# A change to a kernel

A Trainium2 kernel in Tile. Each change is traced through the code before it is run; then its result is given, and at the end why.

## The inputs

From the reference program:

~~~python
D_MODEL = 1024
BATCH = 1
SEQ = 256
DEPTH = 2
RET_HEADS = 4
RET_DK = 64
RET_DV = 128
RET_CHUNK = 128
ROPE_BASE = 10000.0
POOL_GROUPS = 4
POOL_DIM = 128
POOL_WINDOWS = (2, 4, 8, 16)
GDN_HEADS = 4
GDN_DK = 128
GDN_DV = 128
GDN_CONV = 4
GDN_CHUNK = 64
BRANCH_W = 512
N_BRANCH = 3
MOE_GROUPS = 4
MOE_EXPERTS_PER_GROUP = 4
MOE_TOP_K = 2
MOE_HIDDEN = 512
N_EXPERTS = MOE_GROUPS * MOE_EXPERTS_PER_GROUP
DEEPNORM_ALPHA = (2 * DEPTH) ** 0.25
DEEPNORM_BETA = (8 * DEPTH) ** -0.25
LN_EPS = 1e-5
RMS_EPS = 1e-6
IN_SIZES = (RET_HEADS * RET_DK, RET_HEADS * RET_DK, RET_HEADS * RET_DV, RET_HEADS * RET_DV,
            POOL_GROUPS * POOL_DIM,
            GDN_HEADS * GDN_DK, GDN_HEADS * GDN_DK, GDN_HEADS * GDN_DV, GDN_HEADS * GDN_DV,
            GDN_HEADS, GDN_HEADS,
            N_BRANCH * D_MODEL)
IN_COLS = sum(IN_SIZES)
kernel_name = "hybrid_retention_pool_gdn_hiermoe_deepnorm"
~~~

The reference program's inputs, by name, type and shape:

~~~text
x: float32 [1, 256, 1024]
w_in: float32 [2, 1024, 7176]
pool_w: float32 [2, 4, 128, 128]
pool_scale: float32 [2, 512]
conv_w: float32 [2, 4, 1536]
A_log: float32 [2, 4]
dt_bias: float32 [2, 4]
gdn_norm_w: float32 [2, 128]
w_branch: float32 [2, 3, 512, 1024]
w_out: float32 [2, 1024, 1024]
ln1_g: float32 [2, 1024]
ln1_b: float32 [2, 1024]
router_coarse_w: float32 [2, 1024, 4]
router_coarse_b: float32 [2, 4]
router_fine_w: float32 [2, 1024, 16]
router_fine_b: float32 [2, 16]
w_gate: float32 [2, 16, 1024, 512]
w_up: float32 [2, 16, 1024, 512]
w_down: float32 [2, 16, 512, 1024]
ln2_g: float32 [2, 1024]
ln2_b: float32 [2, 1024]
~~~

## The kernel

This version passes the check below. Parts that the changes do not touch are left out, as marked.

~~~python
import math
from contextlib import ExitStack
import numpy as np
import concourse.bass as bass
import concourse.tile as tile
from concourse import mybir
from concourse._compat import with_exitstack
F32 = mybir.dt.float32
F32R = mybir.dt.float32r
I32 = mybir.dt.int32
BF16 = mybir.dt.bfloat16
AF = mybir.ActivationFunctionType
ALU = mybir.AluOpType
AX = mybir.AxisListType
ET = mybir.EngineType
PSUM = bass.MemoryType.PSUM
P = 128
T = 256
D = 1024
DEPTH = 2
ALPHA = (2 * DEPTH) ** 0.25
LN_EPS = 1e-5
RMS_EPS = 1e-6
WINDOWS = (2, 4, 8, 16)
SLOTS = 32
NE = 16
BIG = 1e30
COL = {"rqk": 0, "rv": 512, "rg": 1024, "pu": 1536, "gq": 2048, "gk": 2560, "gv": 3072, "gz": 3584,
       "ba": 4096, "gate": 4104}
GROUPS = (0, 2, 1, 3)
CONST = {}
CONST_W = 0
for _n, _w in (("ident", P), ("sel8", 8), ("selr", 20), ("sel4", 4), ("tri", P), ("ones", P), ("iota", P), ("before", 80),
               ("quad", 4), ("mhalf", 16)):
    CONST[_n] = (CONST_W, _w)
    CONST_W += _w
FIRST_W = CONST["tri"][0]
# ... lines 38 to 45 left out
def make_consts():
    c = np.zeros((P, CONST_W), np.float32)
    def put(name, a):
        o, w = CONST[name]
        c[:, o:o + w] = np.asarray(a, np.float64).reshape(P, w)
# ... lines 51 to 59 left out
    put("ones", np.ones((P, P)))
    put("iota", np.broadcast_to(np.arange(1, P + 1), (P, P)))
    t = np.arange(256)[None, :]
    band = []
# ... lines 64 to 79 left out
    put("sel8", j % 32 == np.arange(8)[None, :])
    put("selr", j % 32 == np.array(list(GROUPS) + [4 + 4 * g + f for g in GROUPS for f in range(4)])[None, :])
    put("sel4", j == 32 * np.arange(4)[None, :])
    return c
@with_exitstack
def trunk(ctx: ExitStack, tc: tile.TileContext, x, w_in, pool_w, pool_scale, conv_w, A_log, dt_bias, gdn_norm_w,
# ... lines 86 to 89 left out
    cpool = ctx.enter_context(tc.tile_pool(name="cpool", bufs=1))
    pool = ctx.enter_context(tc.tile_pool(name="pool", bufs=1))
    pa = ctx.enter_context(tc.tile_pool(name="pa", bufs=4, space=PSUM))
    pt = ctx.enter_context(tc.tile_pool(name="pt", bufs=3, space=PSUM))
    pg_ = ctx.enter_context(tc.tile_pool(name="pg", bufs=1, space=PSUM))
    uid = [0]
    def mk(shape, tag, dt=F32, bufs=1, pool_=None):
        uid[0] += 1
        return (pool_ or pool).tile(shape, dt, tag=tag, name=f"{tag}_{uid[0]}", bufs=bufs)
    def ps_a():
        return mk([P, 512], "a", bufs=4, pool_=pa)
    turn = [0]
    def ps_t():
        turn[0] += 1
        if turn[0] > 0 and turn[0] % 4 == 0:
            return mk([P, 512], "g", bufs=1, pool_=pg_)
        return mk([P, 512], "t", bufs=3, pool_=pt)
    def ps4():
        return ps_t().rearrange("p (h i) -> p h i", h=4)
    def ps2():
        return ps_t().rearrange("p (h i) -> p h i", h=2)
    def page(tag, dt=F32, bufs=1, n=1024):
        return mk([P, n], tag, dt, bufs)
    def h4(t):
        return t.rearrange("p (h i) -> p h i", h=4)
    def bh4(t):
        return t.rearrange("p (b h i) -> p b h i", b=2, h=4)
    def dump(name, ap):
        if name in dbg:
            nc.gpsimd.dma_start(dbg[name], ap)
    def small(tag, shape, dt=F32, bufs=1):
        return mk(shape, "s_" + tag, dt, bufs)
    xt = cpool.tile([P, 2, D], F32, name="xt")
    cst = cpool.tile([P, DENSE_0], F32, name="cst")
    for b in range(2):
        nc.sync.dma_start(xt[:, b, :], x[0, b * P:(b + 1) * P, :])
        if b == 0:
            nc.sync.dma_start(cst[:, 0:FIRST_W], consts[:, 0:FIRST_W])
    R = [mk([P, 2048], f"R{i}") for i in range(5)]
    Mb = [mk([P, 2048], f"M{i}") for i in range(10)]
    T16 = mk([P, 2048], "T16")
    toks = [T16[:, 0:1024], T16[:, 1024:2048]]
    whs, wls = [], []
    def nxt(slots):
        slots.append(slots.pop(0))
        return slots[-1]
    def slots(dt):
        return [mk([P, 2048], n, dt) for n in ("X1", "X2", "W0", "W1")]
    def C(name):
        o, w = CONST[name]
        if o < DENSE_0:
            return cst[:, o:o + w]
        if o < DENSE_1:
            return Mb[8][:, o - DENSE_0:o - DENSE_0 + w]
        return Mb[9][:, o - DENSE_1:o - DENSE_1 + w]
    ident, lt, maskd, tri, ones = C("ident"), C("lt"), C("maskd"), C("tri"), C("ones")
    sel8, selr, sel4 = C("sel8"), C("selr"), C("sel4")
    mlev = C("mlev").rearrange("p (l i) -> p l i", l=6)
    iota = C("iota")
    band0 = C("band")[:, 0:1024].rearrange("p (g t) -> p g t", g=4)
    band1 = C("band")[:, 1024:1536].rearrange("p (g t) -> p g t", g=4)
# ... lines 151 to 153 left out
    chan = cpool.tile([P, 104], F32, name="chan")
    trib = cpool.tile([P, P], BF16, name="trib")
    onesb = cpool.tile([P, P], BF16, name="onesb")
    def load_prep():
        nc.sync.dma_start(cst[:, FIRST_W:], consts[:, FIRST_W:DENSE_0])
        prep = page("zs", bufs=2, n=512)
        nc.sync.dma_start(prep[0:96, 0:P], conv_w.rearrange("l i (c p) -> (l i c) p", p=P))
        nc.sync.dma_start(prep[96:104, 0:P], pool_scale.rearrange("l (g p) -> (l g) p", p=P))
        pch = ps_t()
        nc.vector.tensor_copy(trib, tri)
        nc.vector.tensor_copy(onesb, ones)
        nc.tensor.transpose(pch[:, 0:104], prep[0:104, 0:P], ident[0:104, 0:104])
        nc.vector.tensor_copy(chan, pch[:, 0:104])
    ring = list(R)
    def pieces(src, cond=None):
        r = ring.pop(0)
        ring.append(r)
        views, at = [], 0
        for piece in r if type(r) is tuple else (r,):
            k = piece.shape[1] * src.shape[1] // 2048
            views.append(piece.rearrange("p (a b) -> p a b", a=k))
            if cond is None:
                nc.sync.dma_start(views[-1], src[:, at:at + k, :])
            else:
                nc.sync.dma_start(views[-1], src[:, at:at + k, :], cond=cond)
            at += k
        return views
    def unit(src):
        return pieces(src)[0]
    def rows(ap2):
        return ap2.rearrange("(p k) c -> p k c", p=P)
    def kp(ap2):
        return ap2.rearrange("(k p) c -> p k c", p=P)
    last_pow = [None]
    def rstd_of(src_var, n, eps, tag):
        ve = small(tag + "v", [P, n])
        nc.vector.tensor_scalar_add(ve, src_var, eps)
        r = small(tag, [P, n])
        last_pow[0] = nc.gpsimd.tensor_tensor(r, ve, C("mhalf")[:, 0:n], op=ALU.pow)
        return r
    def layer_norm(b, halves, g_bc, b_bc):
        st = small("lnst", [P, 2, 6], bufs=2)
        mv = small("lnmv", [P, 2], bufs=2)
        for c in range(2):
            nc.vector.bn_stats(st[:, c, :], halves[c])
        nc.vector.bn_aggr(mv, st)
        r = rstd_of(mv[:, 1:2], 1, LN_EPS, "lnr")
        on_dve = (0, 1) if b else (0,)
        if b == 0:
            nmr = small("nmr", [P, 1])
# ... lines 204 to 215 left out
    def bcast(t, src, n):
        nc.gpsimd.dma_start(t[:, 0:n], src.to_broadcast([P, n]))
        return t[:, 0:n]
    def transpose_rows(src, b, evac):
        s = src.rearrange("p (c k) -> p k c", k=8)
        for q in range(2):
            p = ps4()
            for j in range(4):
                nc.tensor.transpose(p[:, j, :], s[:, 4 * q + j, :], ident)
            evac(p, slice(4 * q, 4 * q + 4), slice(b * P, (b + 1) * P))
    def split_evac(hi, lo):
        def f(p, ks, ts_):
            nc.scalar.copy(hi[:, ks, ts_], p)
            nc.vector.tensor_sub(lo[:, ks, ts_], p, hi[:, ks, ts_])
        return f
    def split_w(src, n=None):
        wh = nxt(whs)
        wl = nxt(wls)
        h, lo = (wh, wl) if n is None else (w.rearrange("p (k n) -> p k n", n=n) for w in (wh, wl))
        nc.scalar.copy(h, src)
        nc.vector.tensor_sub(lo, src, h)
        return wh, wl
    def mm3(acc, hi, lo, wh, wl, first, last):
        nc.tensor.matmul(acc, hi, wh, start=first, stop=False)
        nc.tensor.matmul(acc, lo, wh, start=False, stop=False)
        nc.tensor.matmul(acc, hi, wl, start=False, stop=last)
    def mh(t):
        return t[:, None, :].to_broadcast([P, 4, P])
    def flat(v):
        return v.rearrange("p a b -> p (a b)")
    tbs = [slice(0, P), slice(P, T)]
    for l in range(DEPTH):
# ... lines 248 to 253 left out
        def proj(c0):
            acc = [ps_a(), ps_a()]
            for hf in range(2):
                u = unit(rows(w_in[l])[:, 4 * hf:4 * hf + 4, c0:c0 + 512])
                for q in range(2):
                    wh, wl = split_w(flat(u[:, 2 * q:2 * q + 2, :]))
                    for kk in range(2):
                        k = 4 * hf + 2 * q + kk
                        s = slice(kk * 512, kk * 512 + 512)
                        for b in range(2):
                            mm3(acc[b], xh[:, k, tbs[b]], xl[:, k, tbs[b]], wh[:, s], wl[:, s], k == 0, k == 7)
            return acc
# ... lines 266 to 283 left out
                    def w(i):
                        c = l * 48 + i * 12 + ci * 4 + h
                        return chan[:, c:c + 1]
# ... lines 287 to 292 left out
        K = gdn_conv("gk", 1, h4(Mb[0][:, 0:1024]))
        Q = gdn_conv("gq", 0, h4(Mb[0][:, 1024:2048]))
        V = gdn_conv("gv", 2, h4(Mb[5][:, 0:1024]))
        def sm(tag, shape=None):
            return small(tag, shape or [P, 2, 4])
# ... lines 298 to 314 left out
        def bc2(t):
            return t[:, None, :].to_broadcast([P, 2, 4])
# ... lines 317 to 336 left out
        for s, src in ((0, K), (1, Q)):
# ... lines 338 to 360 left out
        U, E = bh4(Mb[1][:, 0:1024]), bh4(Mb[1][:, 1024:2048])
# ... lines 362 to 366 left out
        pg = ps_t()[:, 0:8]
# ... lines 368 to 442 left out
        WT = bh4(Mb[0][:, 0:1024])
        UU = U
# ... lines 445 to 454 left out
        GO = bh4(Mb[5][:, 0:1024])
# ... lines 456 to 496 left out
        def new_y():
            return mk([P, 4, T], "yh", F32R), mk([P, 4, T], "yl", F32R)
        def lift(r, yh, yl):
            first = mixed[0] is None
            if first:
# ... lines 502 to 509 left out
            for half in range(2):
# ... lines 511 to 517 left out
                for b in range(2):
                    if first:
                        nc.vector.tensor_tensor(mixed[b][:, s], acc[b][half], gates[b][:, s], op=ALU.mult)
                    else:
                        nc.vector.tensor_tensor(gates[b][:, s], acc[b][half], gates[b][:, s], op=ALU.mult)
                        (nc.gpsimd if r == 0 else nc.vector).tensor_add(mixed[b][:, s], mixed[b][:, s], gates[b][:, s])
        def transpose_y(src, b, yh, yl):
            p = ps4()
            for h in range(4):
                nc.tensor.transpose(p[:, h, :], src[:, h, :], ident)
            nc.scalar.copy(yh[:, :, tbs[b]], p)
            nc.vector.tensor_sub(yl[:, :, tbs[b]], p, yh[:, :, tbs[b]])
        acc = proj(COL["rqk"])
# ... lines 531 to 533 left out
        acc = proj(COL["rv"])
# ... lines 535 to 576 left out
        acc = proj(COL["rg"])
# ... lines 578 to 586 left out
        acc = proj(COL["pu"])
# ... lines 588 to 593 left out
        yh, yl = new_y()
# ... lines 595 to 614 left out
        yh, yl = new_y()
# ... lines 616 to 618 left out
        acc = proj(COL["gz"])
# ... lines 620 to 627 left out
        yh, yl = new_y()
# ... lines 629 to 638 left out
        acc = [[ps_a(), ps_a()], [ps_a(), ps_a()]]
        for u4 in range(4):
            u = unit(rows(w_out[l])[:, 2 * u4:2 * u4 + 2, :])
            ws = [split_w(u[:, kk, :]) for kk in range(2)]
            order = [(kk, b) for kk in range(2) for b in range(2)] if u4 < 3 else [(kk, b) for b in range(2) for kk in range(2)]
            for kk, b in order:
                k = 2 * u4 + kk
                wh, wl = ws[kk]
                for half in range(2):
                    s = slice(half * 512, half * 512 + 512)
                    mm3(acc[b][half], mxh[:, k, tbs[b]], mxl[:, k, tbs[b]], wh[:, s], wl[:, s], k == 0, k == 7)
        for b in range(2):
            for half in range(2):
                s = slice(half * 512, half * 512 + 512)
                nc.vector.scalar_tensor_tensor(xt[:, b, s], xt[:, b, s], ALPHA, acc[b][half], op0=ALU.mult, op1=ALU.add)
            layer_norm(b, [xt[:, b, 0:512], xt[:, b, 512:1024]], lng, lnb)
        dump(f"x1_{l}", xt)
        acc = [[ps_a(), ps_a()], [ps_a(), ps_a()]]
        aid = small("row", [P, P])
        nc.gpsimd.tensor_scalar_mul(aid, ident, ALPHA)
        def start_acc(b, half, after=None):
            with tc.issue_after(after.ins) if after else ExitStack():
                nc.tensor.matmul(acc[b][half], aid, xt[:, b, half * 512:half * 512 + 512], start=True, stop=False)
        start_acc(0, 0)
        wr = small("wsm", [P, 8, 32])
        nc.vector.memset(wr, 0.0)
        nc.gpsimd.dma_start(wr[:, :, 0:4], rows(rc_w[l]))
        nc.gpsimd.dma_start(wr[:, :, 4:20], rows(rf_w[l]))
        rbn, rb = small("rbn", [P, 20]), small("rb", [P, 20])
        nc.gpsimd.dma_start(rbn[:, 0:4], rc_b[l:l + 1, :].to_broadcast([P, 4]))
        nc.gpsimd.dma_start(rbn[:, 4:20], rf_b[l:l + 1, :].to_broadcast([P, 16]))
        for at, g in enumerate(GROUPS):
            nc.gpsimd.tensor_copy(rb[:, at:at + 1], rbn[:, g:g + 1])
            nc.gpsimd.tensor_copy(rb[:, 4 + 4 * at:8 + 4 * at], rbn[:, 4 + 4 * g:8 + 4 * g])
        X1, X2, W0, W1 = slots(F32)
        xT = X1.rearrange("p (k t) -> p k t", k=8)
        def ev32(p, ks, ts_):
            nc.scalar.copy(xT[:, ks, ts_], p)
        for b in range(2):
            transpose_rows(xt[:, b, :], b, ev32)
        p = ps_t()
        for i in range(2):
            for j in range(4):
                k = 4 * i + j
                nc.tensor.matmul(p[32 * j:32 * j + 32, 0:T], wr[:, k, :], xT[:, k, :],
                                 start=i == 0, stop=i == 1, tile_position=(0, 32 * j))
        part = page("zs", bufs=2, n=512)
        nc.vector.tensor_copy(part[:, 0:T], p[:, 0:T])
        plg = ps_t()[:, 0:40].rearrange("p (b c) -> p b c", b=2)
        for b in range(2):
            routed = nc.tensor.matmul(plg[:, b, :], part[:, tbs[b]], selr, start=True, stop=True)
        lg = small("lg", [P, 2, 20])
        nc.vector.tensor_tensor(lg, plg, rb[:, None, :].to_broadcast([P, 2, 20]), op=ALU.add)
        start_acc(0, 1, routed)
        def b4(t):
            return t[:, :, None].to_broadcast([P, 2, 4])
        lg5 = lg.rearrange("p b (g e) -> p (b g) e", g=5)
        other = lg5[:, :, None, :].to_broadcast([P, 10, 4, 4])
        own = lg5[:, :, :, None].to_broadcast([P, 10, 4, 4])
        ge, gt = (page("ul", bufs=2, n=160).rearrange("p (b x) -> p b x", b=2) for _ in range(2))
        beat = small("beat", [P, 2, 5, 4])
        nc.vector.tensor_tensor(ge.rearrange("p b (g e o) -> p (b g) e o", g=5, e=4), other, own, op=ALU.is_ge)
        nc.vector.tensor_tensor(gt.rearrange("p b (g e o) -> p (b g) e o", g=5, e=4), other, own, op=ALU.is_gt)
        nc.vector.tensor_tensor(ge, ge, C("before")[:, None, :].to_broadcast([P, 2, 80]), op=ALU.mult)
        nc.vector.tensor_tensor(ge, ge, gt, op=ALU.max)
        nc.vector.tensor_reduce(beat.rearrange("p b g e -> p (b g e)"),
                                ge.rearrange("p b (x o) -> p (b x) o", o=4), axis=AX.X, op=ALU.add)
        ohg = small("ohg", [P, 2, 4])
        nc.vector.tensor_scalar(ohg, beat[:, :, 0, :], 0.0, None, op0=ALU.is_equal)
        fine = beat[:, :, 1:5, :]
        og = ohg[:, :, :, None].to_broadcast([P, 2, 4, 4])
        sel = small("sel", [P, 2, 4, 4], BF16)
        for b in range(2):
            nc.vector.scalar_tensor_tensor(sel[:, b].rearrange("p e g -> p g e"), fine[:, b], 1.5, og[:, b],
                                           op0=ALU.is_lt, op1=ALU.mult)
        sel = sel.rearrange("p b e g -> p (b e g)")
        pp = ps_t()[:, 0:48]
        nc.tensor.matmul(pp[:, 0:32], trib, sel, start=True, stop=False)
        nc.tensor.matmul(pp[:, 16:32], onesb, sel[:, 0:16], start=False, stop=True)
        nc.tensor.matmul(pp[:, 32:48], onesb, sel[:, 0:16], start=True, stop=False)
        counted = nc.tensor.matmul(pp[:, 32:48], onesb, sel[:, 16:32], start=False, stop=True)
        start_acc(1, 0, counted)
        pos = small("pos", [P, 2, 16])
        nc.vector.scalar_tensor_tensor(pos.rearrange("p b e -> p (b e)"), pp[:, 0:32], 1.0, sel, op0=ALU.add, op1=ALU.mult)
        G2 = page("t2", bufs=2, n=512).rearrange("p (i b e s) -> p i b e s", i=2, b=2, e=4)
        gT2 = mk([P, 2, T], "t2", F32R, 2)
        def quad_slots(q):
            G = G2[:, q % 2]
            if q == 0:
                for b in range(2):
                    nc.vector.tensor_tensor(G[:, b], pos[:, b, 0:4, None].to_broadcast([P, 4, SLOTS]),
                                            iota[:, None, 0:SLOTS].to_broadcast([P, 4, SLOTS]), op=ALU.is_equal)
            else:
                for b in range(2):
                    for e in range(4):
                        nc.gpsimd.tensor_scalar(G[:, b, e, :], iota[:, 0:SLOTS], pos[:, b, 4 * q + e:4 * q + e + 1], None,
                                                op0=ALU.is_equal)
            return [G[:, b].rearrange("p e s -> p (e s)") for b in range(2)]
        xks = [xt[:, b, :].rearrange("p (c k) -> p k c", k=8) for b in range(2)]
        xgs = [X1[:, 1024 * i:1024 * i + 1024].rearrange("p (k s) -> p k s", k=8) for i in range(2)]
        def gather(dst, picks, ks, turns, at=None):
            at = ks[0] if at is None else at
            p = ps_t()
            width = dst.shape[2]
            view = p[:, 0:len(ks) * width].rearrange("p (k s) -> p k s", s=width)
            for i, k in enumerate(ks):
                for b in range(2):
                    done = nc.tensor.matmul(view[:, i, :], xks[b][:, k, :], picks[b], start=b == 0, stop=b == 1)
            if turns % 2:
                nc.vector.tensor_copy(dst[:, at:at + len(ks), :], view)
            else:
                nc.scalar.copy(dst[:, at:at + len(ks), :], view)
            return done
        Gq = quad_slots(0)
        cnt = small("cnt", [P, 16], I32)
        nc.vector.tensor_copy(cnt, pp[:, 32:48])
        for i in range(4):
            done = gather(xgs[0], Gq, [2 * i, 2 * i + 1], i)
        start_acc(1, 1, done)
        scratch = page("zs", bufs=2, n=512)[:, 0:128]
        oh1, oh2, dif = (scratch[:, 32 * i:32 * i + 32].rearrange("p (b g e) -> p b g e", b=2, g=4)
                         for i in range(3))
        mx, ce, pg = small("mx", [P, 2]), small("ce", [P, 2, 4]), small("pg", [P, 2])
        e2, w1 = small("e2", [P, 2]), small("w1", [P, 2])
        for b in range(2):
            nc.vector.scalar_tensor_tensor(oh1[:, b], fine[:, b], 0.0, og[:, b], op0=ALU.is_equal, op1=ALU.mult)
            nc.vector.scalar_tensor_tensor(oh2[:, b], fine[:, b], 1.0, og[:, b], op0=ALU.is_equal, op1=ALU.mult)
        nc.vector.tensor_reduce(mx, lg[:, :, 0:4], axis=AX.X, op=ALU.max)
        nc.vector.tensor_sub(dif, oh2, oh1)
        nc.vector.tensor_sub(ce, lg[:, :, 0:4], b4(mx))
        nc.vector.tensor_mul(dif, dif, lg[:, :, 4:20].rearrange("p b (g e) -> p b g e", g=4))
        nc.scalar.activation(ce, ce, AF.Exp)
        nc.vector.tensor_reduce(e2, dif.rearrange("p b g e -> p b (g e)"), axis=AX.X, op=ALU.add)
        nc.vector.tensor_reduce(pg, ce, axis=AX.X, op=ALU.add)
        nc.scalar.activation(e2, e2, AF.Exp)
        ahead = small("brk", [P, 2])
        nc.scalar.activation(ahead, e2, AF.Silu)
        nc.vector.reciprocal(pg, pg)
        nc.vector.tensor_scalar_add(w1, e2, 1.0)
        nc.vector.reciprocal(w1, w1)
        nc.vector.tensor_mul(w1, w1, pg)
        nc.vector.tensor_mul(e2, e2, w1)
        comb = small("comb", [P, 2, 4, 4])
        for b in range(2):
            nc.vector.tensor_scalar_mul(oh1[:, b], oh1[:, b], w1[:, b:b + 1])
        for b in range(2):
            nc.vector.scalar_tensor_tensor(comb[:, b].rearrange("p e g -> p g e"), oh2[:, b], e2[:, b:b + 1], oh1[:, b],
                                           op0=ALU.mult, op1=ALU.add)
        comb = comb.rearrange("p b e g -> p b (e g)")
        dump(f"comb{l}", comb)
        spv = nc.values_load_multi_w_load_instructions(cnt[0:1, :], engines=[ET.SP], min_val=0, max_val=T)[1]
        dense_ring = list(ring)
        halves = (page("mix0"), mk([P, 1024], "W2"))
        ring[:] = [Mb[i] for i in (0, 1, 2, 3, 4, 8, 7, 9, 6, 5)] + ring + [halves, W0, W1, X2, T16]
        held = len(ring)
        units = []
        def expert_unit(i):
            e, j = divmod(i, 6)
            we_ = GROUPS[e % 4] * 4 + e // 4
            if j < 4:
                src = rows((w_up if j % 2 else w_gate)[l, we_])[:, 4 * (j // 2):4 * (j // 2) + 4, :]
            else:
                src = kp(w_down[l, we_])[:, 2 * (j - 4):2 * (j - 4) + 2, :]
            units.append([v[:, k, :] for v in pieces(src, spv[e] > 0 if i >= held else None) for k in range(v.shape[1])])
        def fetch(upto):
            while len(units) < min(upto, 6 * NE):
                expert_unit(len(units))
        hh, hoT = (page("ul", bufs=2, n=512) for _ in range(2))
        y = page("yh")
        gg = small("wsm", [P, 2, P])
        nc.gpsimd.memset(hh, 0.0)
        nc.gpsimd.memset(y, 0.0)
        gu = mk([P, 512], "g", bufs=1, pool_=pg_)
        turn[0] = -100000
        def weigh(hi, lo, src, w):
            nc.scalar.activation(hi, src, AF.Identity, scale=w)
            nc.vector.scalar_tensor_tensor(lo, src, w, hi, op0=ALU.mult, op1=ALU.subtract)
        def picks(eng, e, base):
            for b in range(2):
                eng.tensor_scalar(gg[:, b, :], iota, float(base), pos[:, b, e:e + 1], op0=ALU.add, op1=ALU.is_equal)
        def slot_turn(e, n):
            goT = mk([P, 512], "zs", F32R, 2)[:, 0:T]
            wo = small("wo", [P, 1])
            p = ps_t()
            for j in range(P // n):
                out = p[n * j:n * j + n]
                for b in range(2):
                    nc.tensor.matmul(out[:, tbs[b]], gg[:, b, 0:n], ident, start=True, stop=True, tile_position=(0, n * j))
                for b in range(2):
                    nc.tensor.matmul(out[:, T:T + 1], gg[:, b, 0:n], comb[:, b, e:e + 1], start=b == 0, stop=b == 1,
                                     tile_position=(0, n * j))
            nc.vector.tensor_copy(goT, p[:, 0:T])
            nc.vector.tensor_copy(wo, p[:, T:T + 1])
            return goT, wo
        def gathered(n):
            xo = []
            for i in range(2):
                xo.append(page("zs", bufs=2, n=512)[:, 0:4 * n].rearrange("p (k s) -> p k s", k=4))
                gather(xo[i], [gg[:, b, 0:n] for b in range(2)], list(range(4 * i, 4 * i + 4)), i, 0)
            return [xo[k // 4][:, k % 4, :] for k in range(8)]
        def overflow_64(e, light=False):
            u = units[6 * e:6 * e + 6]
            xo = gathered(64)
            p = ps_t()
            for k in range(8):
                for j in range(2):
                    nc.tensor.matmul(p[64 * j:64 * j + 64, :], xo[k], u[j + 2 * (k // 4)][k % 4],
                                     start=k == 0, stop=k == 7, tile_position=(0, 64 * j))
            ho = page("yl", n=512)
            nc.scalar.activation(ho[64:128, :], p[0:64, :], AF.Silu)
            nc.vector.tensor_mul(ho[64:128, :], ho[64:128, :], p[64:128, :])
            goT, wo = slot_turn(e, 64)
            p = ps_t()
            for k in range(4):
                nc.tensor.transpose(p[:, 64 * k:64 * k + 64], ho[64:128, k * P:(k + 1) * P], ident[64:128, 64:128])
            nc.scalar.copy(hoT[:, 0:T], p[:, 0:T])
            p = ps_t()
            for k in range(4):
                for j in range(2):
                    nc.tensor.matmul(p[64 * j:64 * j + 64, :], hoT[:, 64 * k:64 * k + 64], u[4 + k // 2][k % 2][:, 512 * j:512 * j + 512],
                                     start=k == 0, stop=k == 3, tile_position=(0, 64 * j))
            yo = mk([P, 2, 512], "mix1", F32R)
            weigh(yo[:, 0, :], yo[:, 1, :], p, wo)
            for i in range(2):
                for b in range(2):
                    for j in range(2):
                        r = slice(64 * j, 64 * j + 64)
                        nc.tensor.matmul(acc[b][j], goT[r, tbs[b]], yo[r, i, :], start=False, stop=False)
        def overflow_128(e):
            u = units[6 * e:6 * e + 6]
            xo = gathered(P)
            pr = ps_t(), ps_t()
            for j, p in enumerate(pr):
                for k in range(8):
                    nc.tensor.matmul(p, xo[k], u[j + 2 * (k // 4)][k % 4], start=k == 0, stop=k == 7)
            ho = page("yl", n=512)
            nc.scalar.activation(ho, pr[0], AF.Silu)
            nc.vector.tensor_mul(ho, ho, pr[1])
            goT, wo = slot_turn(e, P)
            p = ps4()
            for k in range(4):
                nc.tensor.transpose(p[:, k, :], ho[:, k * P:(k + 1) * P], ident)
            nc.scalar.copy(h4(hoT), p)
            hi, lo = mk([P, D], "mix1", F32R), mk([P, D], "yl", F32R)
            for half in range(2):
                s = slice(half * 512, half * 512 + 512)
                p = ps_t()
                for k in range(4):
                    nc.tensor.matmul(p, hoT[:, k * P:k * P + P], u[4 + k // 2][k % 2][:, s], start=k == 0, stop=k == 3)
                weigh(hi[:, s], lo[:, s], p, wo)
                for yy in (hi, lo):
                    for b in range(2):
                        nc.tensor.matmul(acc[b][half], goT[:, tbs[b]], yy[:, s], start=False, stop=False)
        def gate_up(e):
            xg = xgs[e // 4 % 2]
            es = slice(e % 4 * SLOTS, (e % 4 + 1) * SLOTS)
            p = gu
            for k in range(8):
                for j in range(4):
                    c = (j % 2) * 256
                    nc.tensor.matmul(p[32 * j:32 * j + 32, 0:256], xg[:, k, es],
                                     units[6 * e + j // 2 + 2 * (k // 4)][k % 4][:, c:c + 256], start=k == 0, stop=k == 7,
                                     tile_position=(0, 32 * j))
            nc.scalar.activation(hh[64:128, 0:256], p[0:64, 0:256], AF.Silu)
            nc.vector.tensor_mul(hh[64:128, 256:512], hh[64:128, 0:256], p[64:128, 0:256])
        def turned(e):
            p = ps_t()[:, 0:128].rearrange("p (c s) -> p c s", c=2)
            for c in range(2):
                nc.tensor.transpose(p[:, c, :], hh[64:128, 256 + c * P:256 + (c + 1) * P], ident[64:128, 64:128])
            hT = small("hT", [P, 2, 2, SLOTS])
            nc.vector.tensor_copy(hT, p.rearrange("p c (f s) -> p f c s", f=2))
            return hT
        def down(e, hT):
            p = ps_t()
            for k in range(4):
                for j in range(4):
                    nc.tensor.matmul(p[32 * j:32 * j + 32, 0:256], hT[:, k // 2, k % 2, :],
                                     units[6 * e + 4 + k // 2][k % 2][:, 256 * j:256 * j + 256], start=k == 0, stop=k == 3,
                                     tile_position=(0, 32 * j))
            ys = slice(32 * (e % 4), 32 * (e % 4) + 32)
            for j in range(4):
                dst, src = y[ys, 256 * j:256 * j + 256], p[32 * j:32 * j + 32, 0:256]
                if j % 2:
                    nc.vector.tensor_copy(dst, src)
                else:
                    nc.scalar.copy(dst, src)
        def slot_rows(G, q):
            p = ps_t()
            for b in range(2):
                nc.tensor.transpose(p[:, tbs[b]], G[b], ident)
            for b in range(2):
                nc.tensor.matmul(p[:, T:T + 4], G[b], comb[:, b, 4 * q:4 * q + 4], start=b == 0, stop=b == 1)
            gT = gT2[:, q % 2]
            nc.scalar.copy(gT, p[:, 0:T])
            wq, w4 = small(("mx", "pg")[q % 2], [P, 1]), small("ce", [P, 4])
            nc.vector.tensor_tensor(w4, p[:, T:T + 4], C("quad"), op=ALU.mult)
            nc.vector.tensor_reduce(wq, w4, axis=AX.X, op=ALU.add)
            return gT, wq
        def scatter(gT, wq, last=False):
            hi, lo = mk([P, D], "mix1", F32R), mk([P, D], "yl", F32R)
            for half in range(2):
                s = slice(half * 512, half * 512 + 512)
                weigh(hi[:, s], lo[:, s], y[:, s], wq)
                for i, yy in enumerate((hi, lo)):
                    for b in range(2):
                        nc.tensor.matmul(acc[b][half], gT[:, tbs[b]], yy[:, s], start=False, stop=last and i == 1)
        fetch(held)
        rowsq = {}
        Gs = {0: Gq}
        picks(nc.gpsimd, 0, SLOTS)
        def count(e):
            return nc.values_load(cnt[0:1, e:e + 1], engines=[ET.PE, ET.DVE, ET.Activation], min_val=0, max_val=T,
                                  skip_runtime_bounds_check_because="a count of tokens, at most T")
        n, hT = count(0), None
        for e in range(NE):
            q = e // 4
            def finish():
                if e:
                    down(e - 1, turned(e - 1))
            with tc.If(n > 0) as some:
                with tc.If(n > SLOTS) as more:
                    with tc.If(n > SLOTS + 64) as most:
                        finish()
                        overflow_128(e)
                        gate_up(e)
                    with most.Else():
                        finish()
                        overflow_64(e)
                        gate_up(e)
                    with tc.If(n > SLOTS + P):
                        picks(nc.vector, e, SLOTS + P)
                        overflow_64(e)
                        with tc.If(n > SLOTS + P + 64):
                            picks(nc.vector, e, SLOTS + P + 64)
                            overflow_64(e)
                with more.Else():
                    finish()
                    gate_up(e)
            if e:
                with some.Else():
                    finish()
            fetch(6 * e + 4 + held)
            if e + 1 < NE:
                n = count(e + 1)
                picks(nc.gpsimd, e + 1, SLOTS)
            if q < 3:
                if e % 4 == 0:
                    Gs[q + 1] = quad_slots(q + 1)
                gather(xgs[(q + 1) % 2], Gs[q + 1], [2 * (e % 4), 2 * (e % 4) + 1], e)
            if e % 4 == 2:
                rowsq[q] = slot_rows(Gs[q], q)
            if e % 4 == 0 and q:
                scatter(*rowsq[q - 1])
        down(NE - 1, turned(NE - 1))
        scatter(*rowsq[3], True)
        turn[0] = 0
        gb = ring[0]
        ring[:] = [r for r in ring if any(r is x_ for x_ in R)]
        lng, lnb = gb[:, 0:1024], gb[:, 1024:2048]
        nc.sync.dma_start(lng, ln2_g[l:l + 1, :].to_broadcast([P, D]))
        nc.sync.dma_start(lnb, ln2_b[l:l + 1, :].to_broadcast([P, D]))
        for b in range(2):
            layer_norm(b, acc[b], lng, lnb)
        dump(f"x2_{l}", xt)
    for b in range(2):
        nc.sync.dma_start(out[0, b * P:(b + 1) * P, :], xt[:, b, :])
_INS = ["x", "w_in", "pool_w", "pool_scale", "conv_w", "A_log", "dt_bias", "gdn_norm_w", "w_branch", "w_out",
        "ln1_g", "ln1_b", "router_coarse_w", "router_coarse_b", "router_fine_w", "router_fine_b",
        "w_gate", "w_up", "w_down", "ln2_g", "ln2_b"]
_OUTS = [((1, T, D), "float32")]
def kernel(**inputs):
    import concourse.bacc as _bacc
    from concourse.bass_utils import run_bass_kernel_spmd as _run
    nc = _bacc.Bacc("TRN2", target_bir_lowering=False, num_devices=1)
    arrays, args = {}, []
    inputs = dict(inputs, consts=make_consts())
    for name in _INS + ["consts"]:
        a = np.ascontiguousarray(inputs[name])
        arrays[f"in_{name}_dram"] = a
        args.append(nc.dram_tensor(f"in_{name}_dram", a.shape, mybir.dt.from_np(a.dtype), kind="ExternalInput").ap())
    for i, (shape, dtype) in enumerate(_OUTS):
        dt = mybir.dt.from_np(np.dtype(dtype))
        args.append(nc.dram_tensor(f"out_{i}_dram", shape, dt, kind="ExternalOutput").ap())
    with tile.TileContext(nc) as tc:
        trunk(tc, *args)
    r = _run(nc, [arrays], core_ids=[0])
    return r.results[0]["out_0_dram"]
~~~

## The check

Each version is built for the chip and then run in the instruction-level simulator with its race detector on. The run must end, and the outputs must be finite and agree with the reference within bounds. A version can fail by a data race, a semaphore race, a deadlock, NaN or inf, wrong values, a read of memory that it has not written, or a refusal by the build. The simulator fills memory that was never written with NaN and refuses most reads of bytes that still belong to an earlier tile. Tile gives a tile its slot at its first write; tiles of one tag take their slots in the order in which the code first writes them, while other ready work may be reordered; a deadlock over slots is found when the kernel is built.

## Change 1, to the kernel above

~~~diff
--- before.py
+++ after.py
@@ -101,7 +101,7 @@
     turn = [0]
     def ps_t():
         turn[0] += 1
-        if turn[0] > 0 and turn[0] % 4 == 0:
+        if turn[0] % 4 == 0:
             return mk([P, 512], "g", bufs=1, pool_=pg_)
         return mk([P, 512], "t", bufs=3, pool_=pt)
     def ps4():
@@ -736,9 +736,8 @@
             return [G[:, b].rearrange("p e s -> p (e s)") for b in range(2)]
         xks = [xt[:, b, :].rearrange("p (c k) -> p k c", k=8) for b in range(2)]
         xgs = [X1[:, 1024 * i:1024 * i + 1024].rearrange("p (k s) -> p k s", k=8) for i in range(2)]
-        def gather(dst, picks, ks, turns, at=None):
+        def gather(dst, picks, ks, turns, p, at=None):
             at = ks[0] if at is None else at
-            p = ps_t()
             width = dst.shape[2]
             view = p[:, 0:len(ks) * width].rearrange("p (k s) -> p k s", s=width)
             for i, k in enumerate(ks):
@@ -752,9 +751,8 @@
         Gq = quad_slots(0)
         cnt = small("cnt", [P, 16], I32)
         nc.vector.tensor_copy(cnt, pp[:, 32:48])
-        for i in range(4):
-            done = gather(xgs[0], Gq, [2 * i, 2 * i + 1], i)
-        start_acc(1, 1, done)
+        for i in range(2):
+            done = gather(xgs[0], Gq, [2 * i, 2 * i + 1], i, ps_t())
         scratch = page("zs", bufs=2, n=512)[:, 0:128]
         oh1, oh2, dif = (scratch[:, 32 * i:32 * i + 32].rearrange("p (b g e) -> p b g e", b=2, g=4)
                          for i in range(3))
@@ -808,18 +806,19 @@
         gg = small("wsm", [P, 2, P])
         nc.gpsimd.memset(hh, 0.0)
         nc.gpsimd.memset(y, 0.0)
-        gu = mk([P, 512], "g", bufs=1, pool_=pg_)
-        turn[0] = -100000
-        def weigh(hi, lo, src, w):
-            nc.scalar.activation(hi, src, AF.Identity, scale=w)
-            nc.vector.scalar_tensor_tensor(lo, src, w, hi, op0=ALU.mult, op1=ALU.subtract)
+        turn[0] = 0
+        gu_0, bank_t, bank_c, gu_1 = (ps_t() for _ in range(4))
+        gus = [gu_1, gu_0]
+        def weigh(h, r, src, w):
+            nc.scalar.activation(h, src, AF.Identity, scale=w)
+            nc.vector.scalar_tensor_tensor(r, src, w, h, op0=ALU.mult, op1=ALU.subtract)
         def picks(eng, e, base):
             for b in range(2):
-                eng.tensor_scalar(gg[:, b, :], iota, float(base), pos[:, b, e:e + 1], op0=ALU.add, op1=ALU.is_equal)
-        def slot_turn(e, n):
+                last = eng.tensor_scalar(gg[:, b, :], iota, float(base), pos[:, b, e:e + 1], op0=ALU.add, op1=ALU.is_equal)
+            return last
+        def slot_turn(e, n, p):
             goT = mk([P, 512], "zs", F32R, 2)[:, 0:T]
             wo = small("wo", [P, 1])
-            p = ps_t()
             for j in range(P // n):
                 out = p[n * j:n * j + n]
                 for b in range(2):
@@ -830,70 +829,76 @@
             nc.vector.tensor_copy(goT, p[:, 0:T])
             nc.vector.tensor_copy(wo, p[:, T:T + 1])
             return goT, wo
-        def gathered(n):
+        def gathered(e, n):
             xo = []
             for i in range(2):
                 xo.append(page("zs", bufs=2, n=512)[:, 0:4 * n].rearrange("p (k s) -> p k s", k=4))
-                gather(xo[i], [gg[:, b, 0:n] for b in range(2)], list(range(4 * i, 4 * i + 4)), i, 0)
+                gather(xo[i], [gg[:, b, 0:n] for b in range(2)], list(range(4 * i, 4 * i + 4)), i,
+                       bank_t if i else gus[e % 2], 0)
             return [xo[k // 4][:, k % 4, :] for k in range(8)]
-        def overflow_64(e, light=False):
+        def overflow_64(e, between=None):
             u = units[6 * e:6 * e + 6]
-            xo = gathered(64)
-            p = ps_t()
+            xo = gathered(e, 64)
+            if between:
+                between(gus[e % 2])
+            p = bank_t
             for k in range(8):
                 for j in range(2):
                     nc.tensor.matmul(p[64 * j:64 * j + 64, :], xo[k], u[j + 2 * (k // 4)][k % 4],
                                      start=k == 0, stop=k == 7, tile_position=(0, 64 * j))
-            ho = page("yl", n=512)
+            ho = hoT
             nc.scalar.activation(ho[64:128, :], p[0:64, :], AF.Silu)
             nc.vector.tensor_mul(ho[64:128, :], ho[64:128, :], p[64:128, :])
-            goT, wo = slot_turn(e, 64)
-            p = ps_t()
+            goT, wo = slot_turn(e, 64, bank_c)
+            p = bank_t
             for k in range(4):
                 nc.tensor.transpose(p[:, 64 * k:64 * k + 64], ho[64:128, k * P:(k + 1) * P], ident[64:128, 64:128])
             nc.scalar.copy(hoT[:, 0:T], p[:, 0:T])
-            p = ps_t()
+            p = bank_t
             for k in range(4):
                 for j in range(2):
                     nc.tensor.matmul(p[64 * j:64 * j + 64, :], hoT[:, 64 * k:64 * k + 64], u[4 + k // 2][k % 2][:, 512 * j:512 * j + 512],
                                      start=k == 0, stop=k == 3, tile_position=(0, 64 * j))
-            yo = mk([P, 2, 512], "mix1", F32R)
-            weigh(yo[:, 0, :], yo[:, 1, :], p, wo)
-            for i in range(2):
+            weigh(hi[:, 0:512], lo[:, 0:512], p, wo)
+            for yy in (hi, lo):
                 for b in range(2):
                     for j in range(2):
                         r = slice(64 * j, 64 * j + 64)
-                        nc.tensor.matmul(acc[b][j], goT[r, tbs[b]], yo[r, i, :], start=False, stop=False)
-        def overflow_128(e):
+                        nc.tensor.matmul(acc[b][j], goT[r, tbs[b]], yy[r, 0:512], start=False, stop=False)
+        def overflow_128(e, between):
             u = units[6 * e:6 * e + 6]
-            xo = gathered(P)
-            pr = ps_t(), ps_t()
+            xo = gathered(e, P)
+            between(bank_c)
+            pr = gus[e % 2], bank_t
             for j, p in enumerate(pr):
                 for k in range(8):
                     nc.tensor.matmul(p, xo[k], u[j + 2 * (k // 4)][k % 4], start=k == 0, stop=k == 7)
-            ho = page("yl", n=512)
+            ho = hoT
             nc.scalar.activation(ho, pr[0], AF.Silu)
             nc.vector.tensor_mul(ho, ho, pr[1])
-            goT, wo = slot_turn(e, P)
-            p = ps4()
+            goT, wo = slot_turn(e, P, bank_c)
+            p = h4(gus[e % 2])
             for k in range(4):
                 nc.tensor.transpose(p[:, k, :], ho[:, k * P:(k + 1) * P], ident)
             nc.scalar.copy(h4(hoT), p)
-            hi, lo = mk([P, D], "mix1", F32R), mk([P, D], "yl", F32R)
             for half in range(2):
                 s = slice(half * 512, half * 512 + 512)
-                p = ps_t()
+                p = bank_t if half else gus[e % 2]
                 for k in range(4):
                     nc.tensor.matmul(p, hoT[:, k * P:k * P + P], u[4 + k // 2][k % 2][:, s], start=k == 0, stop=k == 3)
                 weigh(hi[:, s], lo[:, s], p, wo)
                 for yy in (hi, lo):
                     for b in range(2):
                         nc.tensor.matmul(acc[b][half], goT[:, tbs[b]], yy[:, s], start=False, stop=False)
-        def gate_up(e):
+        def gate_up(e, first=False):
             xg = xgs[e // 4 % 2]
             es = slice(e % 4 * SLOTS, (e % 4 + 1) * SLOTS)
-            p = gu
+            p, hT = gus[e % 2], None
             for k in range(8):
+                if k == 4 and first:
+                    extras(e)
+                    if e:
+                        hT = turned(e - 1)
                 for j in range(4):
                     c = (j % 2) * 256
                     nc.tensor.matmul(p[32 * j:32 * j + 32, 0:256], xg[:, k, es],
@@ -901,15 +906,15 @@
                                      tile_position=(0, 32 * j))
             nc.scalar.activation(hh[64:128, 0:256], p[0:64, 0:256], AF.Silu)
             nc.vector.tensor_mul(hh[64:128, 256:512], hh[64:128, 0:256], p[64:128, 0:256])
-        def turned(e):
-            p = ps_t()[:, 0:128].rearrange("p (c s) -> p c s", c=2)
+            return hT
+        def turned(e, bank=bank_t):
+            p = bank[:, 0:128].rearrange("p (c s) -> p c s", c=2)
             for c in range(2):
                 nc.tensor.transpose(p[:, c, :], hh[64:128, 256 + c * P:256 + (c + 1) * P], ident[64:128, 64:128])
             hT = small("hT", [P, 2, 2, SLOTS])
             nc.vector.tensor_copy(hT, p.rearrange("p c (f s) -> p f c s", f=2))
             return hT
-        def down(e, hT):
-            p = ps_t()
+        def down(e, hT, p=bank_t):
             for k in range(4):
                 for j in range(4):
                     nc.tensor.matmul(p[32 * j:32 * j + 32, 0:256], hT[:, k // 2, k % 2, :],
@@ -918,33 +923,42 @@
             ys = slice(32 * (e % 4), 32 * (e % 4) + 32)
             for j in range(4):
                 dst, src = y[ys, 256 * j:256 * j + 256], p[32 * j:32 * j + 32, 0:256]
-                if j % 2:
-                    nc.vector.tensor_copy(dst, src)
-                else:
-                    nc.scalar.copy(dst, src)
+                nc.scalar.copy(dst, src)
         def slot_rows(G, q):
-            p = ps_t()
+            p = bank_c
             for b in range(2):
                 nc.tensor.transpose(p[:, tbs[b]], G[b], ident)
             for b in range(2):
                 nc.tensor.matmul(p[:, T:T + 4], G[b], comb[:, b, 4 * q:4 * q + 4], start=b == 0, stop=b == 1)
-            gT = gT2[:, q % 2]
-            nc.scalar.copy(gT, p[:, 0:T])
-            wq, w4 = small(("mx", "pg")[q % 2], [P, 1]), small("ce", [P, 4])
+            nc.scalar.copy(gT2[:, q % 2], p[:, 0:T])
             nc.vector.tensor_tensor(w4, p[:, T:T + 4], C("quad"), op=ALU.mult)
-            nc.vector.tensor_reduce(wq, w4, axis=AX.X, op=ALU.add)
-            return gT, wq
-        def scatter(gT, wq, last=False):
-            hi, lo = mk([P, D], "mix1", F32R), mk([P, D], "yl", F32R)
+            nc.vector.tensor_reduce(wqs[q % 2], w4, axis=AX.X, op=ALU.add)
+        def weighed(q):
             for half in range(2):
                 s = slice(half * 512, half * 512 + 512)
-                weigh(hi[:, s], lo[:, s], y[:, s], wq)
+                weigh(hi[:, s], lo[:, s], y[:, s], wqs[q % 2])
+        def scatter(q, last=False):
+            for half in range(2):
+                s = slice(half * 512, half * 512 + 512)
                 for i, yy in enumerate((hi, lo)):
                     for b in range(2):
-                        nc.tensor.matmul(acc[b][half], gT[:, tbs[b]], yy[:, s], start=False, stop=last and i == 1)
+                        nc.tensor.matmul(acc[b][half], gT2[:, q % 2, tbs[b]], yy[:, s], start=False, stop=last and i == 1)
+        def extras(e):
+            q = e // 4
+            if e == 0:
+                gather(xgs[0], Gq, [4, 5], 0, bank_t)
+                gather(xgs[0], Gq, [6, 7], 1, bank_c)
+                nc.tensor.matmul(acc[1][1], aid, xt[:, 1, 512:1024], start=True, stop=False)
+            if q < 3:
+                gather(xgs[(q + 1) % 2], Gs[q + 1], [2 * (e % 4), 2 * (e % 4) + 1], e, bank_c if e else bank_t)
+            if e % 4 == 2:
+                slot_rows(Gs[q], q)
+            if e % 4 == 1 and q:
+                scatter(q - 1)
+        wqs, w4 = (small("mx", [P, 1]), small("pg", [P, 1])), small("ce", [P, 4])
         fetch(held)
-        rowsq = {}
-        Gs = {0: Gq}
+        hi, lo = mk([P, D], "mix1", F32R), mk([P, D], "yl", F32R)
+        Gs = {0: Gq, 1: quad_slots(1)}
         picks(nc.gpsimd, 0, SLOTS)
         def count(e):
             return nc.values_load(cnt[0:1, e:e + 1], engines=[ET.PE, ET.DVE, ET.Activation], min_val=0, max_val=T,
@@ -952,18 +966,17 @@
         n, hT = count(0), None
         for e in range(NE):
             q = e // 4
-            def finish():
+            def finish(bank=bank_t):
+                extras(e)
                 if e:
-                    down(e - 1, turned(e - 1))
+                    down(e - 1, turned(e - 1, bank), bank)
             with tc.If(n > 0) as some:
                 with tc.If(n > SLOTS) as more:
                     with tc.If(n > SLOTS + 64) as most:
-                        finish()
-                        overflow_128(e)
+                        overflow_128(e, finish)
                         gate_up(e)
                     with most.Else():
-                        finish()
-                        overflow_64(e)
+                        overflow_64(e, finish)
                         gate_up(e)
                     with tc.If(n > SLOTS + P):
                         picks(nc.vector, e, SLOTS + P)
@@ -972,26 +985,23 @@
                             picks(nc.vector, e, SLOTS + P + 64)
                             overflow_64(e)
                 with more.Else():
-                    finish()
-                    gate_up(e)
-            if e:
-                with some.Else():
-                    finish()
+                    hT = gate_up(e, True)
+                    if e:
+                        down(e - 1, hT)
+            with some.Else():
+                finish()
             fetch(6 * e + 4 + held)
             if e + 1 < NE:
                 n = count(e + 1)
-                picks(nc.gpsimd, e + 1, SLOTS)
-            if q < 3:
-                if e % 4 == 0:
-                    Gs[q + 1] = quad_slots(q + 1)
-                gather(xgs[(q + 1) % 2], Gs[q + 1], [2 * (e % 4), 2 * (e % 4) + 1], e)
-            if e % 4 == 2:
-                rowsq[q] = slot_rows(Gs[q], q)
+                picked = picks(nc.gpsimd, e + 1, SLOTS)
+            if e % 4 == 3 and q < 2:
+                with tc.issue_after(picked.ins):
+                    Gs[q + 2] = quad_slots(q + 2)
             if e % 4 == 0 and q:
-                scatter(*rowsq[q - 1])
+                weighed(q - 1)
         down(NE - 1, turned(NE - 1))
-        scatter(*rowsq[3], True)
-        turn[0] = 0
+        weighed(3)
+        scatter(3, True)
         gb = ring[0]
         ring[:] = [r for r in ring if any(r is x_ for x_ in R)]
         lng, lnb = gb[:, 0:1024], gb[:, 1024:2048]
~~~

### Trace

1. Hunks in order.
- `ps_t`: the guard `turn[0] > 0` goes.
- `gather` takes its bank `p` as an argument.
- Two gathers, not four, precede the loop, and `start_acc(1, 1, done)` goes.
- `gu` becomes four lasting banks `gu_0, bank_t, bank_c, gu_1`. `weigh` has its parameters renamed, `picks` returns its last instruction, `slot_turn` takes a bank.
- The overflow functions use fixed banks, `ho = hoT`, shared `hi`/`lo` and a `between` callback.
- `gate_up` calls `extras` and `turned` at k == 4.
- `turned` and `down` take a bank, and the copies into `y` all go to ScalarE.
- `slot_rows` writes `gT2`, `wqs` and `w4`. `scatter` splits into `weighed` and `scatter`. `extras` is new.
- The loop moves gather, slot_rows and scatter into the branches. `quad_slots` runs earlier, and `some.Else` also covers e = 0.

2. PSUM slots. `turn[0] = 0`, then four calls give turns 1, 2, 3, 4: three "t" tiles and one "g". With the four "a" tiles in `acc` that is 8 banks, all of PSUM. Does any other `ps_t` call run while they live? Inside the loop every former call now takes a named bank, and the closing `down(NE - 1, turned(NE - 1))` uses `bank_t`. Thus no fourth "t" tile waits for a slot. In the next layer turn continues from 4, the same residue as 0, and the banks are free after their last readers. `gu_0` is first written at e = 1, with no other "t" tile between. No slot cycle appears.

3. Does every runtime path call `extras(e)` exactly once? With n = 0, `some.Else` calls `finish()`. With 1 to 32, `gate_up(e, True)` calls it at k == 4. With 33 to 96, `overflow_64(e, finish)` calls it through `between`. Above 96, `overflow_128(e, finish)` does. The `gate_up(e)` after an overflow has first=False, and the later `overflow_64(e)` calls have between=None. Once on each path.

4. First trip, e = 0. `xgs[0]` holds k 0..3 from the two early gathers (`[0,1]`, `[2,3]`). `gate_up` reads k 0..3, then `extras(0)` gathers `[4, 5]` and `[6, 7]` with at = 4 and 6, and k = 4..7 are read next. On the overflow path `gathered` reads `xks` and `gg` only, and `finish` fills `xgs[0]` before `gate_up`. Views: 2 × 128 = 256 columns, within one bank.

5. Does any accumulating matmul reach `acc[1][1]` before its `start=True`? The start now lies in `extras(0)`. In both overflow functions `between` runs before the first `acc` matmul, and the scatters begin at e = 5. The start is first on every path, the n = 0 path included. `aid` holds tag "s_row" longer, and no printed line between reuses that tag.

6. The open group in `gus[e % 2]` is interrupted after k = 3. The Trainium skill's PSUM page says a `first_mm` clears bits over its own bank and quadrants only. The interrupting matmuls write `bank_t`, `bank_c` and `acc`, which are separate banks, so the partial sums in `gus[e % 2]` survive. The four groups j = 0..3 stand in four different quadrants.

7. `hh` order. `turned(e - 1)` at k == 4 reads `hh[64:128, 256:512]`. The activation and multiply that overwrite `hh` come after the k loop. `down(e - 1, hT)` then follows outside. On the overflow path `finish` runs `turned` and `down` before `gate_up(e)`. The one `hT` buffer is free, because `down(e - 2)` was written an iteration earlier.

8. `overflow_128`, middle trip e = 5. The gather uses `gu_0` and `bank_t`, copied to `xo`. `finish(bank_c)` then runs `extras(5)`: gather in `bank_c`, `scatter(0)`, then turned/down in `bank_c`. Next `pr = gu_0, bank_t` are written and read into `hoT`; `slot_turn` uses `bank_c`; the transposes go to `gu_0` and are copied over `hoT`. Does copying over `hoT` lose data still needed? Its transposes read first, and the copy depends on their output. In `overflow_64` `finish(gus[e % 2])` uses a bank whose gather has already been copied to `xo`. Tile orders each reuse of a bank.

9. `hi`/`lo` are shared between overflow and quad. `weighed(0)` is at the end of iteration 4; `scatter(0)` is in `extras(5)`. Can an overflow overwrite them between? In iteration 5 the first `weigh` comes after `between`, hence after `scatter(0)`; iteration 4's overflows precede `weighed(0)`. The same holds at 8/9 and 12/13. At the end `weighed(3)` and `scatter(3, True)` are adjacent. `overflow_64` writes columns 0:512 on all 128 partitions and reads just those.

10. `y`: expert 3 is downed in iteration 4 before `weighed(0)`; expert 4 overwrites rows 0..31 in iteration 5, after `weighed(0)` has read them. Last: expert 15 is downed after the loop, then `weighed(3)`. Rows are complete each time.

11. `G2` and `gT2` parities. `quad_slots(1)` fills half 1 before the loop, needed by `extras(0)`. At the end of e = 3 `quad_slots(2)` overwrites half 0, whose last reader `slot_rows(Gs[0], 0)` was at e = 2. At e = 7 `quad_slots(3)` overwrites half 1, last read at e = 6. `Gs[3]` is ready for e = 8..11. `gT2[:, 0]` and `wqs[0]` are written at e = 2, last used at e = 5, rewritten at e = 10. `xgs[1]` is filled at e = 0..3 for gate_up(4); its refill begins at e = 8, after gate_up(7).

12. Values carried out of branches: `wqs` and `gT2` are written in `extras(2)`, in every branch by step 3, so `weighed(0)` finds them. First writes in a branch of `hi`, `lo` and the banks do not leave an unwritten read: `weighed` fills `hi`/`lo` fully before scatter, and each bank is written before its copy.

13. Engines. The branch work is on PE, ACT and DVE, the engines of `count`. GpSimd stays outside: `picks` and `quad_slots`, with SBUF operands only. `issue_after(picked.ins)` refers to an earlier GpSimd instruction, so no cycle. `w4` reads PSUM and `quad`, one PSUM input.

14. Different row tiles into one bank? The skill says such PE writes can collide. `turned` uses rows 64..127 into `bank_t`; earlier full-row writes there have been read out by ACT or DVE first, and `down` waits for the `hT` copy. In `overflow_64` j = 0 goes to `acc[b][0]`, j = 1 to `acc[b][1]`, separate banks.

15. Weights. `fetch(6 * e + 4 + held)` reaches unit 6e + 3 of the ring at most, so units 6e + 4 and 6e + 5 remain for the later `down(e)`. Space: no new SBUF tag.

16. Nothing found fails. The left-out lines are not on these paths. The riskiest new access is the shared `hi`/`lo` between `weighed(q - 1)` and `scatter(q - 1)`, closed by `between` preceding the overflow's `weigh`. The forecast is a pass, with residual risk in tiles first written inside branches.

Verdict before the run: it passes the check (chance of passing: 86 in 100).

### Result

The version passed the check.

## Why change 1 passed

A near version deadlocked:

~~~text
DeadlockException: Deadlock detected!
Tile yl_435_5292 (needed by I-5293, InstActivation from kernel.py::878) is waiting for a slot of tag 'yl' of pool 'pool' (bufs=1); all of that tag's slots are held by yl_431_5211.
If the tiles on a line above must be live at the same time, raise bufs= for their tag or give some of them another tag.
  line 1036, in kernel: with tile.TileContext(nc) as tc:
~~~

From that version to this one (the hunks that bear on the fault; 6 others are left out):

~~~diff
--- before.py
+++ after.py
@@ -847,8 +847,8 @@
                     nc.tensor.matmul(p[64 * j:64 * j + 64, :], xo[k], u[j + 2 * (k // 4)][k % 4],
                                      start=k == 0, stop=k == 7, tile_position=(0, 64 * j))
-            ho = page("yl", n=512)
+            ho = hoT
             nc.scalar.activation(ho[64:128, :], p[0:64, :], AF.Silu)
             nc.vector.tensor_mul(ho[64:128, :], ho[64:128, :], p[64:128, :])
-            goT, wo = slot_turn(e, 64, gus[e % 2])
+            goT, wo = slot_turn(e, 64, bank_c)
             p = bank_t
             for k in range(4):
@@ -860,28 +860,26 @@
                     nc.tensor.matmul(p[64 * j:64 * j + 64, :], hoT[:, 64 * k:64 * k + 64], u[4 + k // 2][k % 2][:, 512 * j:512 * j + 512],
                                      start=k == 0, stop=k == 3, tile_position=(0, 64 * j))
-            yo = mk([P, 2, 512], "mix1", F32R)
-            weigh(yo[:, 0, :], yo[:, 1, :], p, wo)
-            for i in range(2):
+            weigh(hi[:, 0:512], lo[:, 0:512], p, wo)
+            for yy in (hi, lo):
                 for b in range(2):
                     for j in range(2):
                         r = slice(64 * j, 64 * j + 64)
-                        nc.tensor.matmul(acc[b][j], goT[r, tbs[b]], yo[r, i, :], start=False, stop=False)
+                        nc.tensor.matmul(acc[b][j], goT[r, tbs[b]], yy[r, 0:512], start=False, stop=False)
         def overflow_128(e, between):
             u = units[6 * e:6 * e + 6]
             xo = gathered(e, P)
-            between()
+            between(bank_c)
             pr = gus[e % 2], bank_t
             for j, p in enumerate(pr):
                 for k in range(8):
                     nc.tensor.matmul(p, xo[k], u[j + 2 * (k // 4)][k % 4], start=k == 0, stop=k == 7)
-            ho = page("yl", n=512)
+            ho = hoT
             nc.scalar.activation(ho, pr[0], AF.Silu)
             nc.vector.tensor_mul(ho, ho, pr[1])
-            goT, wo = slot_turn(e, P, gus[e % 2])
-            p = h4(bank_t)
+            goT, wo = slot_turn(e, P, bank_c)
+            p = h4(gus[e % 2])
             for k in range(4):
                 nc.tensor.transpose(p[:, k, :], ho[:, k * P:(k + 1) * P], ident)
             nc.scalar.copy(h4(hoT), p)
-            hi, lo = mk([P, D], "mix1", F32R), mk([P, D], "yl", F32R)
             for half in range(2):
                 s = slice(half * 512, half * 512 + 512)
@@ -938,13 +935,11 @@
             nc.vector.tensor_reduce(wqs[q % 2], w4, axis=AX.X, op=ALU.add)
         def weighed(q):
-            hi, lo = mk([P, D], "mix1", F32R), mk([P, D], "yl", F32R)
             for half in range(2):
                 s = slice(half * 512, half * 512 + 512)
                 weigh(hi[:, s], lo[:, s], y[:, s], wqs[q % 2])
-            return hi, lo
-        def scatter(q, hl, last=False):
+        def scatter(q, last=False):
             for half in range(2):
                 s = slice(half * 512, half * 512 + 512)
-                for i, yy in enumerate(hl):
+                for i, yy in enumerate((hi, lo)):
                     for b in range(2):
                         nc.tensor.matmul(acc[b][half], gT2[:, q % 2, tbs[b]], yy[:, s], start=False, stop=last and i == 1)
@@ -953,15 +948,15 @@
             if e == 0:
                 gather(xgs[0], Gq, [4, 5], 0, bank_t)
-                gather(xgs[0], Gq, [6, 7], 1, gus[1])
+                gather(xgs[0], Gq, [6, 7], 1, bank_c)
                 nc.tensor.matmul(acc[1][1], aid, xt[:, 1, 512:1024], start=True, stop=False)
             if q < 3:
-                gather(xgs[(q + 1) % 2], Gs[q + 1], [2 * (e % 4), 2 * (e % 4) + 1], e, bank_c)
+                gather(xgs[(q + 1) % 2], Gs[q + 1], [2 * (e % 4), 2 * (e % 4) + 1], e, bank_c if e else bank_t)
             if e % 4 == 2:
                 slot_rows(Gs[q], q)
             if e % 4 == 1 and q:
-                scatter(q - 1, rows_y[q - 1])
+                scatter(q - 1)
         wqs, w4 = (small("mx", [P, 1]), small("pg", [P, 1])), small("ce", [P, 4])
         fetch(held)
-        rows_y = {}
+        hi, lo = mk([P, D], "mix1", F32R), mk([P, D], "yl", F32R)
         Gs = {0: Gq, 1: quad_slots(1)}
         picks(nc.gpsimd, 0, SLOTS)
@@ -1004,7 +999,8 @@
                     Gs[q + 2] = quad_slots(q + 2)
             if e % 4 == 0 and q:
-                rows_y[q - 1] = weighed(q - 1)
+                weighed(q - 1)
         down(NE - 1, turned(NE - 1))
-        scatter(3, weighed(3), True)
+        weighed(3)
+        scatter(3, True)
         gb = ring[0]
         ring[:] = [r for r in ring if any(r is x_ for x_ in R)]
~~~

The easiest break is over SBUF slots in the branches. `weighed(q - 1)` runs outside the `If`s, while `scatter(q - 1)` stands in `extras`, so each sibling branch of the next trip reads its tiles.

In the near version `weighed` made a fresh `hi, lo` on "mix1" and "yl", carried in `rows_y`. The overflow functions wrote `ho = page("yl", n=512)`, also with bufs=1. Counting that diff's lines, 878 is `nc.scalar.activation(ho, pr[0], AF.Silu)` in `overflow_128`. The numbers fit: `yl_431` is `lo`, then two "zs" tiles and one `hT`, then `yl_435` is `ho`. The trip is likely e = 5.

The scatter in that same branch comes earlier, yet `yl_431` still holds the slot: its release depends on all accessors, and the sibling branches, written later, hold more scatters. So `ho` waits inside a branch for a release that cannot come before that branch ends. The rule is the code's bufs=1 plus Tile's release after every accessor; the message names holder and waiter.

Here `hi, lo = mk([P, D], "mix1", F32R), mk([P, D], "yl", F32R)` is made once before the loop, and `ho = hoT` and `weigh(hi[:, 0:512], lo[:, 0:512], p, wo)` make no new tile of those tags in a branch; `hi` and `lo` take their slots once, at their first write, in a branch of trip 0.

On a chip. No chip run of this version is shown, and a pass in the simulator leaves that open.

The trace in hindsight. The forecast was right. Step 9 decided it, for data only: `between` puts `scatter` before the overflow's `weigh`. No step asks whether a tile read in several branches can free its slot inside one; step 2 treats PSUM alone, and step 16 leaves "tiles first written inside branches" open. The result settles that doubt.

Two details are false. Step 2: "with no other "t" tile between"; `bank_t` and `bank_c` are "t" tiles first written at e = 0, harmless with three buffers. Step 11: "`gT2[:, 0]` and `wqs[0]` are written at e = 2, last used at e = 5"; `wqs[0]` is last read by `weighed(0)` at the end of e = 4, while `gT2[:, 0]` is read at e = 5. The counts of banks, units and the other trips hold.

To carry over. When a change moves the reads of a bufs=1 tile into sibling `If` branches, check that no branch first writes another tile of that tag: the earlier tile is released only after its accessors in all the branches.
